# A change to a kernel

A Trainium2 kernel in raw Bass. Each change is traced through the code before it is run; then its result is given, and at the end why.

## The inputs

From the reference program:

~~~python
D_MODEL = 1024
BATCH = 1
SEQ = 1024
DEPTH = 1
DEC_BATCH = 8
DEC_SEQ = 4
PAST_LEN = 8192
PAGE_SIZE = 128
CONV_WIDTH = D_MODEL
CONV_K = 3
GDN_HEADS = 8
GDN_DK = 128
GDN_DV = 128
GDN_CONV_K = 4
GDN_CHUNK = 64
GDN_QK = GDN_HEADS * GDN_DK
GDN_V = GDN_HEADS * GDN_DV
GDN_CONV_CH = 2 * GDN_QK + GDN_V
MEM_TOKENS = 256
MEM_HEADS = 4
MEM_HEAD_DIM = D_MODEL // MEM_HEADS
MEM_Q = MEM_HEADS * MEM_HEAD_DIM
PEER_HEADS = 8
PEER_N_KEYS = 128
PEER_N_EXPERTS = PEER_N_KEYS * PEER_N_KEYS
PEER_D_KEY = 256
PEER_D_HALF = PEER_D_KEY // 2
PEER_TOPK = 16
PEER_BLOCK = 256
N_BRANCHES = 3
EPS = 1e-6
SPLITS = (CONV_WIDTH, CONV_WIDTH, CONV_WIDTH,
          GDN_QK, GDN_QK, GDN_V, GDN_V, GDN_HEADS, GDN_HEADS,
          MEM_Q, N_BRANCHES * D_MODEL)
IN_COLS = 3 * CONV_WIDTH + 2 * GDN_QK + 2 * GDN_V + 2 * GDN_HEADS + MEM_Q + N_BRANCHES * D_MODEL
kernel_name = 'hybrid_conv_gdn_mem_peer_step'
~~~

The reference program's inputs, by name, type and shape:

~~~text
x_prompt: float32 [1, 1024, 1024]
x_sample: float32 [8, 4, 1024]
mem_prompt: float32 [1, 256, 1024]
cache_mem_k: float32 [1, 8, 256, 4, 256]
cache_mem_v: float32 [1, 8, 256, 4, 256]
state_conv: float32 [1, 8, 2, 1024]
state_gdn_conv: float32 [1, 8, 3, 3072]
state_gdn: float32 [1, 8, 8, 128, 128]
norm_mix_g: float32 [1, 1024]
w_in: float32 [1, 1024, 11280]
conv_w: float32 [1, 3, 1024]
gdn_conv_w: float32 [1, 4, 3072]
gdn_a_log: float32 [1, 8]
gdn_dt_bias: float32 [1, 8]
gdn_norm_g: float32 [1, 128]
mem_norm_g: float32 [1, 1024]
w_mem_kv: float32 [1, 1024, 2048]
w_br_conv: float32 [1, 1024, 1024]
w_br_gdn: float32 [1, 1024, 1024]
w_br_mem: float32 [1, 1024, 1024]
w_out: float32 [1, 1024, 1024]
norm_ffn_g: float32 [1, 1024]
peer_w_q: float32 [1, 1024, 2048]
peer_sub_keys: float32 [1, 2, 8, 128, 128]
peer_u: float32 [1, 16384, 1024]
peer_v: float32 [1, 16384, 1024]
final_norm_g: float32 [1024]
~~~

## The kernel

This version passes the check below. Parts that the changes do not touch are left out, as marked.

~~~python
import math
from contextlib import ExitStack
import concourse.bass as bass
from concourse import mybir
P = 128
F32 = mybir.dt.float32
F32R = mybir.dt.float32r
I32 = mybir.dt.int32
U32 = mybir.dt.uint32
ALU = mybir.AluOpType
ACT = mybir.ActivationFunctionType
X = mybir.AxisListType.X
ds = bass.ds
D = 1024
KT = D // P
TP = 1024
NB, TS = 8, 4
# ... lines 18 to 21 left out
NT = 9
CK, GK = 3, 4
H = 8
M = 256
MT = M // P
MH = 4
TOPK = 16
# ... lines 29 to 43 left out
class Weights:
    def __init__(self, nc, ctx, name, slots_of=None):
        def sem(n):
            return nc.alloc_semaphore(f"{name}_{n}")
# ... lines 48 to 56 left out
    def allocate(self, nc, ctx, name):
        self.raw = ctx.enter_context(nc.sbuf_tensor(name + "_raw", [P, 2, KT, P], F32))
        self.high = [ctx.enter_context(nc.sbuf_tensor(f"{name}_high{s}", [P, KT, P], F32R)) for s in range(2)]
        self.low = [ctx.enter_context(nc.sbuf_tensor(f"{name}_low{s}", [P, KT, P], F32R)) for s in range(2)]
def load_weights(sp, wt, dram, column, w, s, first=False):
# ... lines 62 to 86 left out
class Steps:
    def __init__(self, eng, sem, base=0):
        self.eng, self.sem, self.base, self.n = eng, sem, base, 0
    def did(self, instruction):
        instruction.then_inc(self.sem, 1)
        self.n += 1
# ... lines 93 to 102 left out
def start_up(nc, k, io, tmp, xT, high, low, wt, w_ab, w_ab_high, w_ab_low, kT, v_rows, mem_flat):
    tiles = 2 * KT
# ... lines 105 to 107 left out
    place = {item: j for j, item in enumerate(items)}
# ... lines 109 to 111 left out
    with ExitStack() as ctx:
        def sb(name, shape):
            return ctx.enter_context(nc.sbuf_tensor("su_" + name, shape, F32))
        def sem(name):
            return nc.alloc_semaphore("su_" + name)
# ... lines 117 to 131 left out
        turned, mem_kept, x_kept, x_saved = sem("turned"), sem("mem_kept"), sem("x_kept"), sem("x_saved")
# ... lines 133 to 144 left out
        def slot_free(sp, kind, t):
            if kind in ("mem", "x"):
                sp.wait_ge(turned, 2 * t + 2 + (2 * MT if kind == "x" else 0))
# ... lines 148 to 152 left out
        def _(sp):
            for j, (kind, t) in enumerate(items):
# ... lines 155 to 164 left out
                elif kind == "rows_a":
                    sp.dma_start(dst[0:A_TAP, :], io["state_conv"].rearrange("b t c -> (b t) c")).then_inc(landed[s], 16)
                    sp.dma_start(dst[A_TAP:A_GAIN, :], io["conv_w"]).then_inc(landed[s], 16)
                    for n, name in enumerate(("norm_mix_g", "norm_ffn_g", "final_norm_g", "mem_norm_g")):
# ... lines 169 to 191 left out
        def _(pool):
            pool.memset(k["ident"][:, :], 0.0).then_inc(filled, 1)
            pool.memset(k["ones"][:, :], 1.0).then_inc(filled, 1)
            pool.wait_ge(filled, 1)
            pool.affine_select(out=k["ident"][:, :], in_=k["ident"][:, :], compare_op=ALU.not_equal, fill=1.0,
# ... lines 197 to 217 left out
        def _(pe):
# ... lines 219 to 225 left out
            def turn(kind, t):
                arrive(kind, t)
                size = P if kind == "mem" else x_size[t]
                for half in range(2):
                    q = 2 * t + half + (0 if kind == "mem" else 2 * MT)
                    bank_free(q)
                    for c in range(4):
                        at = (4 * half + c) * P
                        last = pe.transpose(ps_t[:, q % 3, c * P:c * P + size], slot(kind, t)[0:size, at:at + P],
                                            k["ident"][0:size, 0:size])
                    last.then_inc(turned, 1)
            def turn_channels(g):
                kind, t, rows = ("rows_a", 0, A_ROWS) if g == 0 else ("rows_g", g - 1, G_ROWS)
                arrive(kind, t)
                for c in range(KT):
                    last = pe.transpose(ps_r[:, g % 2, 32 * c:32 * c + rows], slot(kind, t)[0:rows, c * P:(c + 1) * P],
                                        k["ident"][0:rows, 0:rows])
# ... lines 243 to 263 left out
            def turn_kv(t):
# ... lines 265 to 270 left out
                for m in range(MT):
                    last = pe.transpose(ps_r[:, t % 2, m * P:(m + 1) * P], src[:, m * P:(m + 1) * P], k["ident"][:, :])
# ... lines 273 to 308 left out
        def _(act):
            def keep_x(t):
                for half in range(2):
                    q = 2 * MT + 2 * t + half
                    act.wait_ge(turned, q + 1)
# ... lines 314 to 377 left out
        def _(dve):
# ... lines 379 to 407 left out
            for q in range(2 * MT):
                dve.wait_ge(turned, q + 1)
# ... lines 410 to 456 left out
def project_in(nc, k, io, tmp, high, low, wt, w_ab_high, w_ab_low):
    starts, total = {}, 0
    for name, tiles, _ in RUNS:
# ... lines 460 to 463 left out
    with ExitStack() as ctx:
        def sb(name, shape, dt=F32):
            return ctx.enter_context(nc.sbuf_tensor(name, shape, dt))
        def sem(name):
            return nc.alloc_semaphore(name)
        ps = ctx.enter_context(nc.psum_tensor("p_in", [P, 2, 4, 512], F32))
# ... lines 470 to 514 left out
        def _(pe):
# ... lines 516 to 530 left out
            for t in range(NT):
                last = pe.transpose(ps[:, 1, 3, t * 2 * H:(t + 1) * 2 * H], ab[:, t * P:(t + 1) * P],
                                    k["ident"][0:2 * H, 0:2 * H])
# ... lines 534 to 540 left out
            for q in range(8):
# ... lines 542 to 544 left out
                for t in range(4):
# ... lines 546 to 548 left out
                    last = pe.transpose(ps[0:rows, 0, 3, t * P:(t + 1) * P], src, k["ident"][:, :])
                last.then_inc(states_turned, 1)
        @block.scalar
        def _(act):
# ... lines 553 to 558 left out
            def conv_turn(i, first=False):
                for v in range(2):
                    if not first:
                        act.wait_ge(convolved, 2 * i + v - 1)
                    for j, dst in enumerate((gate_u, gate_b, gate_c)):
# ... lines 564 to 603 left out
        def _(dve):
# ... lines 605 to 611 left out
            own.did(dve.tensor_copy(ab_rows[:, :, :], ps[:, 1, 3, 0:NT * 2 * H].rearrange("p (t c) -> p t c", c=2 * H)))
            own.wait()
            bias = k["dt_bias"][:, :].unsqueeze(1).broadcast_to([P, NT, H])
            own.did(dve.tensor_tensor(soft[:, 0, :, :], ab_rows[:, :, 0:H], bias, ALU.add))
            own.wait()
            own.did(dve.tensor_scalar(soft[:, 2, :, :], soft[:, 0, :, :], 0.0, None, ALU.max))
            own.wait()
            own.did(dve.scalar_tensor_tensor(out=soft[:, 1, :, :], in0=soft[:, 2, :, :], scalar=2.0,
# ... lines 620 to 622 left out
            own.did(dve.tensor_tensor(soft[:, 3, :, :], soft[:, 1, :, :], soft[:, 2, :, :], ALU.add))
            own.wait()
            rate = k["a_log"][:, :].unsqueeze(1).broadcast_to([P, NT, H])
            own.did(dve.tensor_tensor(soft[:, 0, :, :], soft[:, 3, :, :], rate, ALU.mult))
            own.wait()
            dve.tensor_scalar(k["glog"][:, :, :], soft[:, 0, :, :], -1.0, None, ALU.mult)
            def taps(own, s, kk):
# ... lines 630 to 632 left out
                for j in range(kk):
# ... lines 634 to 637 left out
                    else:
                        own.wait()
                        dve.scalar_tensor_tensor(out=conv_out[:, s, 0:TP], in0=a, scalar=tap,
                                                 in1=conv_out[:, s, 0:TP], op0=ALU.mult, op1=ALU.add)
                        last = dve.scalar_tensor_tensor(out=out_s, in0=b, scalar=tap, in1=out_s,
                                                        op0=ALU.mult, op1=ALU.add)
                    if j < kk - 1:
                        own.did(last)
                return last
            def load_taps(own, s, c, chan, state, kk):
                own.did(dve.tensor_copy(conv_in_s[:, s, :, GK - kk:GK - 1],
                                        chan[:, ds(c, 1), 0:state].rearrange("p o (b t) -> p (o b) t", t=kk - 1)))
                own.did(dve.tensor_copy(tap_now[:, s:s + 1, 0:kk], chan[:, ds(c, 1), state:state + kk]))
# ... lines 651 to 654 left out
            def conv_turn(i, first=False):
                for v in range(2):
# ... lines 657 to 660 left out
                    own.did(dve.tensor_tensor(conv_in_s[:, v, :, GK - 1:GK - 1 + TS],
# ... lines 662 to 664 left out
                    own.did(keep_state(v, 2 * i + v, new_a, CK))
                    own.did(taps(own, v, CK))
# ... lines 667 to 674 left out
            def qkv_turn(i, first=False):
                for s in range(2):
# ... lines 677 to 682 left out
                    own.did(keep_state(s, 2 * i + s, new_g, GK))
# ... lines 684 to 700 left out
def attend(nc, k, io, tmp, kT, v_rows, q, qs, q_in, qs_in):
    tiles = TP // P
    R = MH * TS
    with ExitStack() as ctx:
        def sb(name, shape, dt=F32):
            return ctx.enter_context(nc.sbuf_tensor("at_" + name, shape, dt))
        def sem(name):
            return nc.alloc_semaphore("at_" + name)
# ... lines 709 to 714 left out
        keysT = sb("keysT", [P, 2, KT, M])
# ... lines 716 to 723 left out
        scored, topped, biased, raised, inverted, normed, turned, kept, summed, out_kept = (
            sem(n) for n in ("scored", "topped", "biased", "raised", "inverted", "normed", "turned", "kept", "summed", "out_kept"))
# ... lines 726 to 739 left out
        def keys_half(g):
            return keysT[:, (g // 4) % 2, 4 * (g % 2):4 * (g % 2) + 4, (g // 2 % 2) * P:(g // 2 % 2 + 1) * P]
# ... lines 742 to 756 left out
        def _(pool):
# ... lines 758 to 760 left out
            for b in range(NB):
                for h in range(MH):
                    row = b * R + h * TS
                    last = pool.tensor_copy(qpad[:, b, 2 * h:2 * h + 2, row:row + TS], qs[:, 2 * h:2 * h + 2, b * TS:(b + 1) * TS])
# ... lines 765 to 772 left out
        def _(pe):
# ... lines 774 to 782 left out
            def turn(t):
# ... lines 784 to 786 left out
                for b in range(MH * MT):
                    last = pe.transpose(probs_turned[:, b, :], probs[:, t % 2, b // MT, (b % MT) * P:(b % MT + 1) * P], k["ident"][:, :])
                last.then_inc(turned, 1)
# ... lines 790 to 798 left out
            def turn_keys(b):
# ... lines 800 to 802 left out
                for g in range(4 * b, 4 * b + 4):
                    if g >= 4:
                        pe.wait_ge(s_kept_dve if g % 2 else s_kept_act, (g - 4) // 2 + 1)
                    for c in range(4):
                        at = (4 * (g % 2) + c) * P
                        last = pe.transpose(keys_bank(g)[:, c, :], cache[:, b, g // 2 % 2, at:at + P], k["ident"][:, :])
                    last.then_inc(s_turned, 1)
            def sample_scores(b):
# ... lines 811 to 813 left out
                for c in range(KT):
                    last = pe.matmul(s_scores, qpad[:, b, c, :], keysT[:, b % 2, c, :],
# ... lines 816 to 832 left out
            for m in range(MT):
                last = pe.transpose(keys_bank(0)[:, m, :], s_probs[:, m * P:(m + 1) * P], k["ident"][:, :])
# ... lines 835 to 845 left out
            for c in range(KT):
                last = pe.transpose(s_columns[:, c, :], s_rows[:, c * P:(c + 1) * P], k["ident"][:, :])
            last.then_inc(rows_turned, 1)
        @block.scalar
        def _(act):
# ... lines 851 to 859 left out
            def keep(t):
                act.wait_ge(turned, t + 1)
# ... lines 862 to 885 left out
        def _(dve):
            def find_top(t):
                dve.wait_ge(scored, t + 1)
                dve.reduce_max(top[:, t % 2, :], scores_of(t), X).then_inc(topped, 1)
# ... lines 890 to 921 left out
            dve.reduce_max(s_top[:, :], s_scores, X).then_inc(soft, 1)
# ... lines 923 to 940 left out
def over_heads(mask, heads=HG):
    return mask.unsqueeze(1).broadcast_to([mask.shape[0], heads, mask.shape[1]])
def over_columns(values, columns=P):
    return values.unsqueeze(2).broadcast_to([values.shape[0], values.shape[1], columns])
def gates_and_samples(nc, k, io, tmp, high, low, wt, w0, q, qs, q_in, qs_in):
    tiles = 3 * KT
# ... lines 947 to 951 left out
    with ExitStack() as ctx:
        def sb(name, shape, dt=F32):
            return ctx.enter_context(nc.sbuf_tensor("gs_" + name, shape, dt))
        def sem(name):
            return nc.alloc_semaphore("gs_" + name)
# ... lines 957 to 959 left out
        upto, after = sb("upto", [NS, NS]), sb("after", [NS, NS])
# ... lines 961 to 978 left out
        ps = ctx.enter_context(nc.psum_tensor("gs_ps", [P, 4, 512], F32))
# ... lines 980 to 984 left out
        cut, gates_made, summed, raised, weighed, beta_made = (
            sem(n) for n in ("cut", "gates_made", "summed", "raised", "weighed", "beta_made"))
# ... lines 987 to 1016 left out
        def _(pool):
# ... lines 1018 to 1025 left out
            def pad_queries(hf):
                if hf:
                    pool.wait_ge(state_done, hf)
                pool.tensor_tensor(wq[:, :, :, 1, :], qkv[:, 0, hf * HS:(hf + 1) * HS, :].unsqueeze(2).broadcast_to([P, HS, NB, NS]),
                                   seq_mask[:, :, :].unsqueeze(1).broadcast_to([P, HS, NB, NS]), ALU.mult).then_inc(q_padded, 1)
# ... lines 1031 to 1039 left out
            for n, s in enumerate(LEVELS[0:2]):
# ... lines 1041 to 1060 left out
        def _(pe):
# ... lines 1062 to 1078 left out
            def turn(out, src, n):
                for h in range(HS):
                    last = pe.transpose(out[:, h, :], src[:, h, :], k["ident"][0:n, 0:n])
# ... lines 1082 to 1243 left out
        def _(dve):
            dve.tensor_tensor(upto[:, :], k["upto"][0:NS, 0:NS], k["same_seq"][:, :], ALU.mult).then_inc(cut, 1)
            dve.tensor_tensor(after[:, :], k["after"][0:NS, 0:NS], k["same_seq"][:, :], ALU.mult).then_inc(cut, 1)
# ... lines 1247 to 1261 left out
            def half(hf):
# ... lines 1263 to 1274 left out
                dve.tensor_tensor(inv[:, :, :], over_heads(k["ident"][0:NS, 0:NS], HS), Lm[:, 0, :, :], ALU.subtract).then_inc(inv_made, 1)
                dve.wait_ge(mask_turned, hf + 1)
                dve.tensor_tensor(invT[:, :, :], over_heads(k["ident"][0:NS, 0:NS], HS), small(0, 0), ALU.subtract).then_inc(invT_made, 1)
# ... lines 1278 to 1289 left out
                dve.tensor_tensor(wq[:, :, :, 0, :], small(3, 0, P).unsqueeze(2).broadcast_to([P, HS, NB, NS]),
                                  seq_mask[:, :, :].unsqueeze(1).broadcast_to([P, HS, NB, NS]), ALU.mult).then_inc(w_kept, 1)
# ... lines 1292 to 1299 left out
                dve.tensor_tensor(o[:, :, :], wide(2), o_state[:, :, :], ALU.add).then_inc(o_made, 1)
# ... lines 1301 to 1317 left out
                for h in range(HS):
# ... lines 1319 to 1321 left out
                    for part in range(2):
                        bs = slice(part * NB // 2, (part + 1) * NB // 2)
                        src = ps[:, 2 * (h % 2) + part, :].rearrange("p (b e) -> p b e", e=P)
                        dve.tensor_tensor(S[:, bs, h, :], S[:, bs, h, :], src, ALU.add).then_inc(S_added, 1)
# ... lines 1326 to 1330 left out
def delta_prompt(nc, k, io, tmp, first, first_in, wt):
# ... lines 1332 to 1335 left out
    with ExitStack() as ctx:
        def sb(name, columns=P):
            return [ctx.enter_context(nc.sbuf_tensor(f"dp_{name}{g}", [P, HG, columns], F32)) for g in range(2)]
        def sem(name):
            return nc.alloc_semaphore("dp_" + name)
# ... lines 1341 to 1351 left out
        R = sb("R", HALF)
# ... lines 1353 to 1420 left out
        def _(pe):
# ... lines 1422 to 1425 left out
            def turn(out, src):
                for h in range(HG):
                    last = pe.transpose(out[:, h, :], src[:, h, :], k["ident"][:, :])
# ... lines 1429 to 1529 left out
            for n, mask in enumerate(("upto", "after", "ones")):
                last = pe.matmul(totals[:, n, :], k[mask][:, :], k["glog"][:, :, :], start=True, stop=True)
            last.then_inc(m["totalled"], 1)
            for step in (sum_q, sum_k, differences):
                for g in range(2):
                    step(g, g)
# ... lines 1536 to 1631 left out
        def _(pool):
# ... lines 1633 to 1640 left out
                pool.tensor_tensor(weight[g][:, :, :], over_heads(k["after"][:, :]), over_columns(beta), ALU.mult).then_inc(m["weighted"], 1)
# ... lines 1642 to 1677 left out
            for n, s in enumerate(LEVELS):
# ... lines 1679 to 1701 left out
        def _(dve):
# ... lines 1703 to 1726 left out
            def keep_couple(t, lv, g):
                dve.wait_ge(m["r_done"], level_at(t, lv - 1, g, NL - 1))
                mask = sibling[:, lv, :].unsqueeze(1).broadcast_to([P, HG, HALF])
# ... lines 1730 to 1748 left out
            def add_up(t, g):
# ... lines 1750 to 1752 left out
                dve.tensor_tensor(S_of(g), S_of(g), B(g, 3), ALU.add).then_inc(m["S_ready"], 1)
                dve.wait_ge(m["o_part"], n + 1)
                dve.wait_ge(m["intra_done"], n + 1)
                dve.tensor_tensor(o[g][:, :, :], o_state[g][:, :, :], B(g, 2), ALU.add).then_inc(m["o_ready"], 1)
            def chunk_turn(t, s, z_in, kind=None):
# ... lines 1758 to 1766 left out
                for g in range(2):
                    dve.wait_ge(m["hot_made"], 2 * t + g + 1)
                    dve.tensor_tensor(inv[g][:, :, :], over_heads(k["ident"][:, :]), inv[g][:, :, :], ALU.subtract).then_inc(m["inv_made"], 1)
# ... lines 1770 to 1859 left out
def multiply_by_rows(pe, wt, high, low, banks, s, cut=None, row_done=None):
# ... lines 1861 to 1872 left out
def merge_branches(nc, k, io, tmp, raw, first_in, high, low, wt, wt_next, gain):
# ... lines 1874 to 1876 left out
    with ExitStack() as ctx:
        def sb(name, shape, dt=F32):
            return ctx.enter_context(nc.sbuf_tensor("mb_" + name, shape, dt))
        def sem(name):
            return nc.alloc_semaphore("mb_" + name)
        ps = ctx.enter_context(nc.psum_tensor("mb_ps", [P, 2, 4, 512], F32))
# ... lines 1883 to 1904 left out
        def _(sp):
# ... lines 1906 to 1909 left out
            for st, (_, name) in enumerate(stages):
# ... lines 1911 to 2076 left out
        def _(dve):
# ... lines 2078 to 2082 left out
            def weigh(st, i, s):
# ... lines 2084 to 2091 left out
                if st:
                    dve.wait_ge(gated, w + 1)
                    dve.tensor_tensor(merged[:, ds(c, 1), :], merged[:, ds(c, 1), :], part[:, s:s + 1, :], ALU.add).then_inc(merged_done, 1)
            def weigh_last():
# ... lines 2096 to 2098 left out
                for n in range(NCH):
# ... lines 2100 to 2102 left out
                    dve.tensor_tensor(at, at, part[:, 1, chunk(n)], ALU.add).then_inc(last_merged, 1)
# ... lines 2104 to 2140 left out
            for u in range(units):
                n, c, w = unit(u)
                dve.wait_ge(wt.product_done, w + 1)
                dve.tensor_tensor(x2T[:, c, chunk(n)], ps[:, u % 2, n, 0:CH], raw[:, c, chunk(n)], ALU.add).then_inc(gated, 1)
# ... lines 2145 to 2158 left out
G = 3
GT = G * P
ND = N - GT
# ... lines 2162 to 2164 left out
HEAD_TILES = 4
ROUTE_TILES = HEAD_TILES * H + 4
SPREAD_TILES = 28
STASHED = ROUTE_TILES + SPREAD_TILES
TOP_A, TOP_B = 4, 4
assert (TOP_A + 1) * (TOP_B + 1) > TOPK
WIDE = TOP_A * TOPK
PAIRS = WIDE + (TOPK - TOP_A) * TOP_B
# ... lines 2173 to 2182 left out
        def sb(name, shape, dt=F32):
            return ctx.enter_context(nc.sbuf_tensor("ea_" + name, shape, dt))
        def sem(name):
            return nc.alloc_semaphore("ea_" + name)
# ... lines 2187 to 2197 left out
        def sb(name, shape, dt=F32):
            return ctx.enter_context(nc.sbuf_tensor("gt_" + name, shape, dt))
# ... lines 2200 to 2207 left out
def gather(pool, table, index, t, slot, row, landed):
    pool.indirect_dma_start(row, None, table, bass.IndirectOffsetOnAxis(ap=index[:, t, slot:slot + 1], axis=0)).then_inc(landed, 16)
def load_u(eng, acts, io, e, s, cut=None):
# ... lines 2211 to 2215 left out
    load_u(eng, acts, io, e, s, cut=e - 1)
# ... lines 2217 to 2230 left out
        act.wait_ge(acts.chunk_done, DC * (e - 1))
    act.copy(acts.uT_high[s][:, :, :], acts.u_raw[:, s, :].rearrange("p (k c) -> p k c", c=P)).then_inc(acts.uT_high_made, 1)
def gelu_chunk(act, acts, tmp, e, nth, s, n, first=False):
    if n == 0 and not first:
        act.wait_ge(acts.stored[s], 16 * nth)
    act.wait_ge(acts.chunk_done, DC * e + n + 1)
    act.activation(acts.coef[:, s, part_of(n)], acts.banks[:, n, 0:CD], ACT.Gelu).then_inc(acts.chunk_kept, 1)
    if n == DC - 1:
        act.wait_ge(acts.chunk_kept, DC * e + n + 1)
        act.dma_start(tmp["acts"][ds(e, 1), :, :].rearrange("o p n -> p (o n)"), acts.coef[:, s, :]).then_inc(acts.stored[s], 16)
def cut_u(dve, acts, e, s):
    dve.wait_ge(acts.uT_high_made, e + 1)
    dve.tensor_tensor(acts.uT_low[s][:, :, :], acts.u_raw[:, s, :].rearrange("p (k c) -> p k c", c=P),
                      acts.uT_high[s][:, :, :].bitcast(F32), ALU.subtract).then_inc(acts.uT_low_made, 1)
def top_experts(nc, k, io, tmp, high, low, room, picks, wt, acts, gt):
    HK = H * TOPK
    TK = NT * TOPK
    tiles = 2 * KT
    with ExitStack() as ctx:
        def sb(name, shape, dt=F32):
            return ctx.enter_context(nc.sbuf_tensor("tk_" + name, shape, dt))
        def sem(name):
# ... lines 2253 to 2269 stand in the diff
        cand_rest = rest[:, :, 0:PAIRS]
        sums = sb("sums", [P, NT, TOPK])
        sums_at = sb("sums_at", [P, NT, TOPK], U32)
        rank_i = sb("rank_i", [P, 2, TK], U32)
        rank_f = sb("rank_f", [P, 4, TK])
        rank = sb("rank", [P, 2, TK])
        is_rank = [picks[:, p * TK * TOPK:(p + 1) * TK * TOPK].rearrange("q (t a) -> q t a", a=TOPK) for p in range(2)]
        chosen = picks[:, 0:3 * (NT - G) * P].rearrange("q (n t) -> q n t", n=3)
        shifted, total, inv = sb("shifted", [P, NT, TOPK]), sb("total", [P, NT]), sb("inv", [P, NT])
        step, passed, ranked, picked0, picked1, shifted_done, raised, rows_turned, rows_kept = (
            sem(n) for n in ("step", "passed", "ranked", "picked0", "picked1", "shifted_done", "raised", "rows_turned", "rows_kept"))
        weighted, folded = sem("weighted"), sem("folded")
        prod_done, prod_kept, h_turned, h_kept = sem("prod_done"), sem("prod_kept"), sem("h_turned"), sem("h_kept")
        steps = 2 * 4 + 11 + 3
        block = ctx.enter_context(nc.Block())
        @block.sync
# ... lines 2286 to 2295 stand in the diff
                for u in range(2):
                    w = 2 * i + u
                    sp.wait_ge(wt.low_made, w - 1)
                    pass_waits(sp, acts.u_passed)
                    sp.dma_start(wt.raw[:, u, :, :], io["peer_w_q"][:, ds(w * P, P)].rearrange("(k p) c -> p k c", p=P)).then_inc(wt.landed[u], 16)
                    for s in range(2):
                        next_u(sp, acts, io, HEAD_TILES * i + 2 * u + s, s)
            for e in range(HEAD_TILES * H, ROUTE_TILES + 2):
                next_u(sp, acts, io, e, e % 2)
        def row(h, n):
            return rows[:, :, n:n + 1, ds(h * TOPK, TOPK)].rearrange("p t o k -> p t (o k)")
        def pick_keys(pool, h):
            for p, picked in enumerate((picked0, picked1)):
                v = is_rank[p].rearrange("p (t k) a -> p t k a", t=NT)
                keys_of = where[p][:, :, :].unsqueeze(2).broadcast_to([P, NT, TOPK, TOPK])
                pool.wait_ge(ranked, 2 * h + p + 1)
                pool.tensor_tensor(v, v, keys_of, ALU.mult).then_inc(weighted, 1)
                pool.wait_ge(weighted, 2 * h + p + 1)
                for n, half in enumerate((8, 4, 2)):
                    pass_waits(pool, passed)
                    pool.tensor_tensor(is_rank[p][:, :, 0:half], is_rank[p][:, :, 0:half], is_rank[p][:, :, half:2 * half], ALU.add).then_inc(folded, 1)
                    pool.wait_ge(folded, 6 * h + 3 * p + n + 1)
# ... lines 2318 to 2329 stand in the diff
            pool.wait_ge(prod_done, NCH * (w - 1))
            pass_waits(pool, wt.passed)
            pool.tensor_copy(wt.high[u][:, :, :], wt.raw[:, u, :, :]).then_inc(wt.high_made, 1)
            pool.wait_ge(wt.high_made, w + 1)
            pool.tensor_tensor(wt.low[u][:, :, :], wt.raw[:, u, :, :], wt.high[u][:, :, :].bitcast(F32),
                               ALU.subtract).then_inc(wt.low_made, 1)
        @block.gpsimd
        def _(pool):
            for s in range(2):
                pool.memset(qT[s][:, N:NT * P], 0.0).then_inc(padded, 1)
            cut_queries(pool, 1, 0)
            with pool.Fori(1, H - 1) as i:
                cut_queries(pool, i, 1)
                cut_queries(pool, i + 1, 0)
                pick_keys(pool, i - 1)
            cut_queries(pool, H - 1, 1)
            pick_keys(pool, H - 2)
            pick_last(pool)
        def score_bank(t):
            return ps[:, t // 4, (t % 4) * P:(t % 4 + 1) * P]
        @block.tensor
        def _(pe):
            def product(i, u, first=False):
# ... lines 2353 to 2359 left out
                            last = pe.matmul(prod[:, n, 0:CH], a[:, kk, :], b[:, kk, chunk(n)],
                                             start=(kk == 0 and a is wt.high[u] and b is high),
                                             stop=(kk == KT - 1 and a is wt.low[u]))
                    last.then_inc(prod_done, 1)
            def scores(i, u, first=False):
                w = 2 * i + u
                pe.wait_ge(prod_kept, NCH * (w + 1))
                if not first:
                    pe.wait_ge(score_kept, w)
                for t in range(NT):
                    last = pe.matmul(score_bank(t), qT[u][:, t * P:(t + 1) * P],
                                     keysT[:, ds(w, 1), :].rearrange("p o k -> p (o k)"), start=True, stop=True)
                last.then_inc(scored, 1)
            def act_tiles(i, u, first=False):
                for s in range(2):
                    for n in range(DC):
                        act_chunk(pe, acts, high, low, HEAD_TILES * i + 2 * u + s, s, n, first=first and s == 0)
            def turn_h(t):
                if t:
                    pe.wait_ge(h_kept, t)
                for c in range(KT):
                    for of in (high, low):
                        last = pe.matmul(prod[:, c // 4, c % 4 * P:(c % 4 + 1) * P], of[:, c, t * P:(t + 1) * P].bitcast(F32),
# ... lines 2383 to 2396 stand in the diff
            with pe.Fori(1, H) as i:
                product(i, 0)
                scores(i - 1, 1)
                act_tiles(i, 0)
                product(i, 1)
                scores(i, 0)
                act_tiles(i, 1)
            scores(H - 1, 1)
            for e in range(HEAD_TILES * H, ROUTE_TILES):
                for n in range(DC):
                    act_chunk(pe, acts, high, low, e, e % 2, n)
# ... lines 2408 to 2414 stand in the diff
                for n in range(3):
                    last = pe.transpose(ps[:, t % 2, n * P:(n + 1) * P], rows[:, t, n, :], k["ident"][:, :])
                last.then_inc(rows_turned, 1)
        @block.scalar
        def _(act):
            def keep_scores(w, s, first=False):
                act.wait_ge(scored, w + 1)
                if not first:
                    act.wait_ge(found, w - 1)
                for b in range(2):
                    act.copy(score[s][:, 4 * b:4 * b + 4, :], ps[:, b, :].rearrange("p (t k) -> p t k", k=P))
                act.copy(score[s][:, NT - 1, :], score_bank(NT - 1)).then_inc(score_kept, 1)
            def keep_q(i, u):
                for n in range(NCH):
                    act.wait_ge(prod_done, NCH * (2 * i + u) + n + 1)
                    act.copy(qT[u][:, chunk(n)], prod[:, n, 0:CH]).then_inc(prod_kept, 1)
            def raise_sums(h):
                act.wait_ge(shifted_done, h + 1)
                act.activation(shifted[:, :, :], shifted[:, :, :], ACT.Exp).then_inc(raised, 1)
            def raise_second(i, u, first=False):
                e = HEAD_TILES * i + 2 * u + 1
                raise_u(act, acts, e, HEAD_TILES // 2 * i + u, 1, first=first)
# ... lines 2437 to 2453 left out
            keep_q(1, 0)
            keep_scores(1, 1, first=True)
            act_tiles(1, 0)
            raise_second(1, 1)
            keep_q(1, 1)
            keep_scores(2, 0)
            act_tiles(1, 1)
            raise_sums(0)
            with act.Fori(2, H) as i:
                raise_second(i, 0)
                keep_q(i, 0)
                keep_scores(2 * i - 1, 1)
                act_tiles(i, 0)
                raise_second(i, 1)
                keep_q(i, 1)
                keep_scores(2 * i, 0)
                act_tiles(i, 1)
                raise_sums(i - 1)
            raise_second(H, 0)
            keep_scores(tiles - 1, 1)
            for e in range(HEAD_TILES * H, ROUTE_TILES):
                if e > HEAD_TILES * H:
                    raise_u(act, acts, e + 1, (e + 1) // 2, (e + 1) % 2)
                for n in range(DC):
                    gelu_chunk(act, acts, tmp, e, e // 2, e % 2, n)
                if e == ROUTE_TILES - 2:
                    raise_sums(H - 1)
            for t in range(G):
                act.wait_ge(h_turned, t + 1)
                act.copy(gt.h_row[t], prod[:, 0:2, :].rearrange("p b (c n) -> p (b c) n", n=P)).then_inc(h_kept, 1)
            for t in range(G, NT):
                act.wait_ge(rows_turned, t - G + 1)
                act.copy(chosen[:, :, (t - G) * P:(t - G + 1) * P], ps[:, t % 2, 0:3 * P].rearrange("p (n c) -> p n c", n=3)).then_inc(rows_kept, 1)
# ... lines 2487 to 2495 stand in the diff
                w = 2 * h + s
                dve.wait_ge(score_kept, w + 1)
                pass_waits(dve, passed)
                for t in range(NT):
                    last = dve.max(out=top[s][:, t, 0:8], in_=score[s][:, t, :])
                own.did(last)
                own.wait()
                pass_waits(dve, passed)
                for t in range(NT):
                    dve.max_index(out=at[s][:, t, 0:8], in_max=top[s][:, t, 0:8], in_values=score[s][:, t, :])
                    last = dve.match_replace(out=rest[:, t, :], in_to_replace=top[s][:, t, 0:8],
                                             in_values=score[s][:, t, :], imm_value=LOWEST)
                own.did(last)
                if between:
                    between()
                own.wait()
                pass_waits(dve, passed)
                for t in range(NT):
                    last = dve.max(out=top[s][:, t, 8:16], in_=rest[:, t, :])
                own.did(last)
                own.wait()
                pass_waits(dve, passed)
                for t in range(NT):
                    last = dve.max_index(out=at[s][:, t, 8:16], in_max=top[s][:, t, 8:16], in_values=rest[:, t, :])
                last.then_inc(found, 1)
                if not first:
                    dve.wait_ge((picked0, picked1)[s], h)
                dve.wait_ge(found, w + 1)
                own.did(dve.tensor_copy(where[s][:, :, :], at[s][:, :, :]))
            def select(h, own, between=None, first=False):
                for a0, a1, nb, at0 in ((0, TOP_A, TOPK, 0), (TOP_A, TOPK, TOP_B, WIDE)):
                    one = top[0][:, :, a0:a1].unsqueeze(3).broadcast_to([P, NT, a1 - a0, nb])
                    two = top[1][:, :, 0:nb].unsqueeze(2).broadcast_to([P, NT, a1 - a0, nb])
                    pairs = cand[:, :, at0:at0 + (a1 - a0) * nb].rearrange("p t (a b) -> p t a b", b=nb)
                    last = dve.tensor_tensor(pairs, one, two, ALU.add)
                own.did(last)
# ... lines 2532 to 2535 left out
                own.did(last)
# ... lines 2537 to 2542 left out
                own.did(last)
                if between:
                    between()
# ... lines 2546 to 2549 left out
                own.did(last)
                own.wait()
                dve.tensor_tensor(shifted[:, :, :], sums[:, :, :], over_columns(sums[:, :, 0], TOPK), ALU.subtract).then_inc(shifted_done, 1)
                for t in range(NT):
                    last = dve.max_index(out=sums_at[:, t, 8:16], in_max=sums[:, t, 8:16], in_values=cand_rest[:, t, :])
                own.did(last)
# ... lines 2556 to 2558 left out
                own.did(dve.tensor_scalar(rank_i[:, 1, :], flat_at, 2, None, ALU.logical_shift_right))
                own.wait()
                dve.tensor_copy(rank_f[:, 2, :], flat_at)
                own.did(dve.tensor_copy(rank_f[:, 0:2, :], rank_i[:, :, :]))
                own.wait()
                own.did(dve.scalar_tensor_tensor(out=rank[:, 0, :], in0=rank_f[:, 1, :], scalar=float(TOP_A - WIDE // TOP_B),
                                                 in1=rank_f[:, 0, :], op0=ALU.add, op1=ALU.max))
                own.wait()
                own.did(dve.tensor_scalar(rank_f[:, 3, :], rank[:, 0, :], float(TOP_B), float(WIDE - TOP_A * TOP_B), ALU.mult, ALU.add))
                own.wait()
                own.did(dve.scalar_tensor_tensor(out=rank_f[:, 3, :], in0=rank[:, 0, :], scalar=float(TOPK), in1=rank_f[:, 3, :],
                                                 op0=ALU.mult, op1=ALU.min))
                own.wait()
                own.did(dve.tensor_tensor(rank[:, 1, :], rank_f[:, 2, :], rank_f[:, 3, :], ALU.subtract))
                own.wait()
                ranks = k["iota"][:, 0:TOPK]
                for p in range(2):
                    if not first:
                        dve.wait_ge((picked0, picked1)[p], h)
                        pass_waits(dve, passed)
                    dve.tensor_tensor(is_rank[p], over_heads(ranks, TK), over_columns(rank[:, p, :], TOPK), ALU.is_equal).then_inc(ranked, 1)
            def weigh(h, own):
                dve.wait_ge(raised, h + 1)
                own.did(dve.tensor_reduce(total[:, :], shifted[:, :, :], X, ALU.add))
                own.wait()
                own.did(dve.reciprocal(inv[:, :], total[:, :]))
                own.wait()
# ... lines 2586 to 2595 stand in the diff
                                                 in1=rows[:, 0:G, 1, :], op0=ALU.mult, op1=ALU.add))
                own.wait()
                dve.tensor_copy(gt.index[:, :, :], rows[:, 0:G, 0, :])
            def even_tiles(h):
                for s in range(2):
                    cut_u(dve, acts, HEAD_TILES * (h + 1) + s, s)
            def odd_tile(h, s):
                cut_u(dve, acts, HEAD_TILES * (h + 1) + 2 + s, s)
            def head(h, first=False):
                own = Steps(dve, step, h * steps - 3)
                if first:
                    own = Steps(dve, step)
                search(h, 0, own, first, between=lambda: even_tiles(h))
                search(h, 1, own, first, between=lambda: odd_tile(h, 0))
                odd_tile(h, 1)
                if not first:
                    weigh(h - 1, own)
                select(h, own, first=first)
                assert own.n == steps - (3 if first else 0), own.n
            head(0, first=True)
            with dve.Fori(1, H - 1) as h:
                head(h)
            h = H - 1
            own = Steps(dve, step, h * steps - 3)
# ... lines 2620 to 2630 stand in the diff
def spread_gates(nc, k, io, tmp, high, low, room, picks, wt, acts, gt):
    UN = 4
    BT = GATE_BLOCK
    blocks = ND // BT
    units = 2 * BT // UN
    rounds = blocks // 2
    TILES = SPREAD_TILES // rounds
    SLOTS = 3
    RING = 3
    MORE = P % rounds
    DOTS = P // rounds
    FIRST = DOTS + MORE
    assert blocks * BT == ND and TILES * rounds == SPREAD_TILES and DOTS % RING == 0
    per_chunk = units // (TILES * DC)
    with ExitStack() as ctx:
        def sb(name, shape, dt=F32):
            return ctx.enter_context(nc.sbuf_tensor("sg_" + name, shape, dt))
        def sem(name):
            return nc.alloc_semaphore("sg_" + name)
        keys = [wt.raw[:, s, :, :].rearrange("q (n u) c -> q n u c", n=2) for s in range(2)] + [sb("keys", [P, 2, UN, P])[:, :, :, :]]
        free = room[:, :, :].rearrange("q c n -> q (c n)")
        out = [free[:, 0:P * BT].rearrange("q (i n) -> q i n", i=P), sb("out1", [P, P, BT])[:, :, :]]
        row = [free[:, P * BT + r * D:P * BT + (r + 1) * D] for r in range(2)] + [picks[:, 3 * (NT - G) * P:3 * (NT - G) * P + D]]
        dots = sb("dots", [P, FIRST])
        ps = ctx.enter_context(nc.psum_tensor("sg_ps", [P, SLOTS, UN, P], F32))
# ... lines 2656 to 2663 left out
        def tile_of(i, j):
            return ROUTE_TILES + TILES * i + j, ROUTE_TILES // 2 + TILES // 2 * i + j // 2, j % 2
# ... lines 2666 to 2669 left out
        def _(pool):
            def gather_next(slot):
                gather(pool, io["peer_u"], gt.index, SUMMED, slot, row[slot % RING], landed[slot % RING])
            for slot in range(RING):
                gather_next(slot)
            for i in range(rounds):
                base = FIRST + DOTS * (i - 1) if i else 0
                for r in range(units):
                    at = (i * units + r) * UN
                    first_key = keys[r % SLOTS][:, 0, :, :]
# ... lines 2680 to 2686 left out
        def _(dve):
            def dot(i, m, first):
# ... lines 2689 to 2693 left out
                u_row = row[r].rearrange("p (c n) -> p c n", n=P)
                dve.tensor_tensor_reduce(out=u_row, in0=u_row, in1=h_row[:, :].rearrange("p (c n) -> p c n", n=P), scale=1.0, scalar=0.0,
                                         op0=ALU.mult, op1=ALU.add, accum_out=dots[:, m:m + 1]).then_inc(row_used, 1)
            def round_of(i, first=False):
# ... lines 2698 to 2701 left out
                for r in range(units):
# ... lines 2703 to 2706 left out
                    all_keys = k["iota"][:, :].unsqueeze(1).unsqueeze(1).broadcast_to([P, 2, UN, P])
                    own_keys = now[:, :, at:at + UN].unsqueeze(3).broadcast_to([P, 2, UN, P])
                    dve.tensor_tensor(keys[s], all_keys, own_keys, ALU.is_equal).then_inc(hot_made, 1)
# ... lines 2710 to 2725 left out
        def _(pe):
            def unit(i, r, first=False):
# ... lines 2728 to 2731 left out
                for u in range(UN):
                    last = pe.matmul(ps[:, s, u, :], keys[s][:, 1, u, :], keys[s][:, 0, u, :], start=True, stop=True)
# ... lines 2734 to 2768 left out
        def _(sp):
            sp.dma_start(gt.x2T, tmp["x2T"][:, :, 0:GT]).then_inc(x2_in, 16)
            with sp.Fori(0, rounds) as i:
                for bs in range(2):
                    for j in range(TILES // 2 * bs, TILES // 2 * bs + TILES // 2):
                        next_u(sp, acts, io, ROUTE_TILES + 2 + TILES * i + j, j % 2)
# ... lines 2775 to 2779 left out
def experts(nc, k, io, tmp, high, low, yT, acts, wt, gt):
# ... lines 2781 to 2789 left out
    with ExitStack() as ctx:
        def sb(name, shape, dt=F32):
            return ctx.enter_context(nc.sbuf_tensor("ex_" + name, shape, dt))
        def sem(name):
            return nc.alloc_semaphore("ex_" + name)
# ... lines 2795 to 2804 left out
        row = [flat[:, KT * ND + r * D:KT * ND + (r + 1) * D] for r in range(3)] + [acts.u_raw[:, s, :] for s in range(2)]
# ... lines 2806 to 2820 left out
        out_rows, out_gain, out_squares = row[0:3], row[3], row[4]
# ... lines 2822 to 2897 left out
        def _(pool):
            def gather_row(g, m):
# ... lines 2900 to 2908 left out
                gather(pool, table, gt.index, t, EACH * g + j, row[nth % RING], row_in[nth % RING])
# ... lines 2910 to 2913 left out
        def _(pe):
# ... lines 2915 to 2917 left out
            def turn_x2(t):
                for c in range(KT):
                    last = pe.transpose(out_banks[t][:, c, :], gt.x2T[:, c, t * P:(t + 1) * P], k["ident"][:, :])
                last.then_inc(x2_turned, 1)
            def values(g, first=False):
# ... lines 2923 to 2927 left out
                for c in range(KT):
# ... lines 2929 to 2933 left out
                    for x, (v_high, v_low, c_high, c_low) in enumerate(tiles):
# ... lines 2935 to 2943 left out
            def turn_out(q):
                n, c = q // KT, q % KT
                pe.wait_ge(summed, KT * turns + q + 1)
                for j in range(3):
# ... lines 2948 to 2950 left out
                    last = pe.transpose(out_banks[j][0:out_size[j], c, :], sumT[:, c, at:at + out_size[j]], k["ident"][:, :])
# ... lines 2952 to 3058 left out
        def _(dve):
# ... lines 3060 to 3084 left out
            def sum_up(g, c):
                dve.wait_ge(multiplied, KT * g + c + 1)
                at = sumT[:, c, :].rearrange("p (n m) -> p n m", n=DC)
                dve.tensor_tensor(at, at, ps_y[:, c % 3, :, 0:CD], ALU.add).then_inc(summed, 1)
            def take_row(g, m):
                r = m % RING
                dve.wait_ge(row_in[r], 16 * (ROWS // RING * g + m // RING) + 16)
                of = row[r].rearrange("p (c n) -> p c n", n=P)
                if m < U_ROWS:
                    t, j = m // EACH, m % EACH
                    dve.tensor_tensor_reduce(out=of, in0=of, in1=gt.h_row[t], scale=1.0, scalar=0.0, op0=ALU.mult, op1=ALU.add,
                                             accum_out=dots[:, t, j:j + 1]).then_inc(row_used, 1)
                else:
# ... lines 3098 to 3100 left out
                    dve.scalar_tensor_tensor(out=gt.sum_row[t], in0=of, scalar=coefs[:, t, j:j + 1], in1=gt.sum_row[t],
                                             op0=ALU.mult, op1=ALU.add).then_inc(row_used, 1)
# ... lines 3103 to 3178 left out
            def sum_last(n, c):
# ... lines 3180 to 3182 left out
                dve.tensor_tensor(at, at, last_bank(q), ALU.add).then_inc(summed, 1)
# ... lines 3184 to 3200 left out
SHAPES = dict(
# ... lines 3202 to 3206 left out
    peer_w_q=(D, 2 * D), peer_sub_keys=(2, H, P, P), peer_u=(NE, D), peer_uT=(NE // P, P, D), peer_v=(NE, D), final_norm_g=(1, D))
# ... lines 3208 to 3211 left out
def build(nc, io):
# ... lines 3213 to 3217 left out
    with ExitStack() as ctx:
        def sb(name, shape, dt=F32):
            return ctx.enter_context(nc.sbuf_tensor(name, shape, dt))
        k = dict(ones=sb("ones", [P, P]), eps=sb("eps", [P, 1]), ident=sb("ident", [P, P]),
                 iota_i=sb("iota_i", [P, P], I32), iota=sb("iota", [P, P]), upto=sb("upto", [P, P]),
                 after=sb("after", [P, P]), same_seq=sb("same_seq", [NS, NS]), chan_a=sb("chan_a", [P, KT, 32]),
# ... lines 3224 to 3247 left out
        with nc.cleanup_on_exit(), nc.sbuf_tensor("yT", [P, KT, N], F32) as yT:
            with ExitStack() as streams:
# ... lines 3250 to 3256 left out
                with nc.cleanup_on_exit(), ExitStack() as part:
# ... lines 3258 to 3262 left out
                    with nc.sbuf_tensor("picks", [P, 2 * NT * TOPK * TOPK], F32) as picks:
# ... lines 3264 to 3274 left out
    io, arrays = {}, {}
    for name, shape in SHAPES.items():
        arrays["in_" + name] = _np.ascontiguousarray(_np.reshape(named[name], shape))
        io[name] = nc.dram_tensor("in_" + name, shape, F32, kind="ExternalInput").ap()
    for name, shape in OUTS.items():
        io[name] = nc.dram_tensor(name, shape, F32, kind="ExternalOutput").ap()
# ... lines 3281 to 3287 left out
~~~

## The check

Each version is built for the chip and then run in the instruction-level simulator with its race detector on. The run must end, and the outputs must be finite and agree with the reference within bounds. A version can fail by a data race, a semaphore race, a deadlock, NaN or inf, wrong values, a read of memory that it has not written, or a refusal by the build. The simulator fills memory that was never written with NaN and refuses most reads of bytes that still belong to an earlier tile.

## Change 1, to the kernel above

~~~diff
--- before.py
+++ after.py
@@ -2253,17 +2253,17 @@
             return nc.alloc_semaphore("tk_" + name)
         ps = ctx.enter_context(nc.psum_tensor("tk_ps", [P, 3, 512], F32))
         prod = ctx.enter_context(nc.psum_tensor("tk_prod", [P, NCH, 512], F32))
-        keys = sb("keys", [P, 2, P])
         keysT = sb("keysT", [P, tiles, P])
         qT = [sb(f"qT{s}", [P, NT * P]) for s in range(2)]
         free = room[:, :, :].rearrange("q c n -> q (c n)")
         score = [free[:, s * NT * P:(s + 1) * NT * P].rearrange("q (t c) -> q t c", t=NT) for s in range(2)]
         rest = free[:, 2 * NT * P:3 * NT * P].rearrange("q (t c) -> q t c", t=NT)
         rows = free[:, 3 * NT * P:6 * NT * P].rearrange("q (t n c) -> q t n c", t=NT, n=3)
+        keys = free[:, 3 * NT * P:3 * NT * P + tiles * P].rearrange("q (h s c) -> q h s c", s=2, c=P)
         cand = free[:, 6 * NT * P:6 * NT * P + NT * PAIRS].rearrange("q (t c) -> q t c", t=NT)
         top = [sb(f"top{s}", [P, NT, TOPK]) for s in range(2)]
         at = [sb(f"at{s}", [P, NT, TOPK], U32) for s in range(2)]
-        keys_in = [sem("keys_in0"), sem("keys_in1")]
+        keys_in = sem("keys_in")
         turned, keysT_kept, padded = sem("turned"), sem("keysT_kept"), sem("padded")
         scored, score_kept, found = (sem(n) for n in ("scored", "score_kept", "found"))
         where = [sb(f"where{s}", [P, NT, TOPK]) for s in range(2)]
@@ -2286,10 +2286,8 @@
         def _(sp):
             for s in range(2):
                 load_u(sp, acts, io, s, s)
-            for w in range(tiles):
-                if w >= 2:
-                    sp.wait_ge(turned, w - 1)
-                sp.dma_start(keys[:, w % 2, :], io["peer_sub_keys"][w % 2, w // 2]).then_inc(keys_in[w % 2], 16)
+            for s in range(2):
+                sp.dma_start(keys[:, :, s, :], io["peer_sub_keys"][s].rearrange("h k d -> k h d")).then_inc(keys_in, 16)
             for s in range(2):
                 next_u(sp, acts, io, 2 + s, s)
             with sp.Fori(1, tiles // 2) as i:
@@ -2318,12 +2316,9 @@
                 pass_waits(pool, passed)
                 pool.tensor_tensor(row(h, p), v[:, :, :, 0], v[:, :, :, 1], ALU.add).then_inc(picked, 1)
         def pick_last(pool):
-            h = H - 1
-            for p, picked in enumerate((picked0, picked1)):
-                v = is_rank[p].rearrange("p (t k) a -> p t k a", t=NT)
-                keys_of = where[p][:, :, :].unsqueeze(2).broadcast_to([P, NT, TOPK, TOPK])
-                pool.wait_ge(ranked, 2 * h + p + 1)
-                pool.tensor_tensor(v, v, keys_of, ALU.mult).then_inc(picked, 1)
+            pool.wait_ge(ranked, 2 * (H - 1) + 1)
+            v = is_rank[0].rearrange("p (t k) a -> p t k a", t=NT)
+            pool.tensor_tensor(v, v, where[0][:, :, :].unsqueeze(2).broadcast_to([P, NT, TOPK, TOPK]), ALU.mult).then_inc(picked0, 1)
         def cut_queries(pool, i, u):
             w = 2 * i + u
             pool.wait_ge(wt.landed[u], 16 * i + 16)
@@ -2383,14 +2378,16 @@
                                          k["ident"][:, :], start=of is high, stop=of is low)
                 last.then_inc(h_turned, 1)
             product(0, 0, first=True)
-            for w in range(tiles):
-                pe.wait_ge(keys_in[w % 2], 16 * (w // 2 + 1))
-                if w >= 2:
-                    pe.wait_ge(keysT_kept, w - 1)
-                pe.transpose(ps[:, w % 2, 0:P], keys[:, w % 2, :], k["ident"][:, :]).then_inc(turned, 1)
+            pe.wait_ge(keys_in, 32)
+            for b in range(tiles // 4):
+                if b >= 3:
+                    pe.wait_ge(keysT_kept, b - 2)
+                for w in range(4 * b, 4 * b + 4):
+                    last = pe.transpose(ps[:, b % 3, w % 4 * P:(w % 4 + 1) * P], keys[:, w // 2, w % 2, :], k["ident"][:, :])
+                last.then_inc(turned, 1)
             act_tiles(0, 0, first=True)
             product(0, 1)
-            pe.wait_ge(keysT_kept, tiles)
+            pe.wait_ge(keysT_kept, tiles // 4)
             pe.wait_ge(padded, 2)
             scores(0, 0, first=True)
             act_tiles(0, 1)
@@ -2408,7 +2405,7 @@
             for t in range(G):
                 turn_h(t)
             pe.wait_ge(score_kept, tiles)
-            pe.wait_ge(step, H * steps + 2)
+            pe.wait_ge(step, H * steps + 3)
             for t in range(G, NT):
                 if t >= G + 2:
                     pe.wait_ge(rows_kept, t - G - 1)
@@ -2487,9 +2484,9 @@
         @block.vector
         def _(dve):
             cut_u(dve, acts, 0, 0)
-            for w in range(tiles):
-                dve.wait_ge(turned, w + 1)
-                dve.tensor_copy(keysT[:, w, :], ps[:, w % 2, 0:P]).then_inc(keysT_kept, 1)
+            for b in range(tiles // 4):
+                dve.wait_ge(turned, b + 1)
+                dve.tensor_copy(keysT[:, 4 * b:4 * b + 4, :], ps[:, b % 3, :].rearrange("q (w c) -> q w c", w=4)).then_inc(keysT_kept, 1)
             for e in range(1, HEAD_TILES):
                 cut_u(dve, acts, e, e % 2)
             def search(h, s, own, first=False, between=None):
@@ -2586,10 +2583,13 @@
                 own.did(dve.tensor_tensor(row(h, 2), shifted[:, :, :], over_columns(inv[:, :], TOPK), ALU.mult))
             def finish_last(own):
                 h = H - 1
+                v = [is_rank[p].rearrange("p (t k) a -> p t k a", t=NT) for p in range(2)]
+                dve.wait_ge(ranked, 2 * h + 2)
+                own.did(dve.tensor_tensor(v[1], v[1], where[1][:, :, :].unsqueeze(2).broadcast_to([P, NT, TOPK, TOPK]), ALU.mult))
                 weigh(h, own)
-                for p, picked in enumerate((picked0, picked1)):
-                    dve.wait_ge(picked, h + 1)
-                    own.did(dve.tensor_reduce(row(h, p), is_rank[p].rearrange("p (t k) a -> p t k a", t=NT), X, ALU.add))
+                own.did(dve.tensor_reduce(row(h, 1), v[1], X, ALU.add))
+                dve.wait_ge(picked0, h + 1)
+                own.did(dve.tensor_reduce(row(h, 0), v[0], X, ALU.add))
                 own.wait()
                 dve.tensor_copy(gt.gate[:, :, :], rows[:, 0:G, 2, :])
                 own.did(dve.scalar_tensor_tensor(out=rows[:, 0:G, 0, :], in0=rows[:, 0:G, 0, :], scalar=float(P),
@@ -2620,11 +2620,11 @@
             def next_tile(n):
                 cut_u(dve, acts, HEAD_TILES * H + n, n % 2)
             search(h, 0, own, between=lambda: next_tile(0))
-            search(h, 1, own, between=lambda: next_tile(1))
-            next_tile(2)
+            next_tile(1)
+            search(h, 1, own, between=lambda: next_tile(2))
+            next_tile(3)
             weigh(h - 1, own)
-            select(h, own, between=lambda: next_tile(3))
-            next_tile(4)
+            select(h, own, between=lambda: next_tile(4))
             own = Steps(dve, step, H * steps - 3)
             finish_last(own)
 GATE_BLOCK = 48
~~~

### Trace

1. The hunks, in order.
   - `keys` moves from its own buffer to floats 3456..5503 of `room`, inside the span of `rows`. `keys_in` becomes one semaphore.
   - SP issues two key DMAs of [128, 8, 128] and drops its `turned` waits.
   - `pick_last` keeps only p = 0. Its p = 1 product and the last `picked1` increment go.
   - PE turns four keys per bank of `tk_ps`, with four `turned` increments. The wait becomes `keysT_kept >= 4`.
   - PE waits for `step >= H*steps+3` where it had +2.
   - DVE copies four keys at a time into `keysT`.
   - `finish_last` makes the p = 1 product on DVE and reorders the reductions.
   - In the last head, `next_tile(1..4)` each move earlier.

2. Are the keys written in full before PE reads them, at the right index? The destination `keys[:, :, s, :]` has shape [128, 8, 128], and the source `"h k d -> k h d"` has the same shape. The two DMAs (s = 0, 1) cover all 2048 floats. PE reads `keys[:, w // 2, w % 2, :]`: w = 0 gives h0,s0, w = 7 gives h3,s1, w = 15 gives h7,s1. The old source was `[w % 2, w // 2]`, the same pair. Two DMAs raise `keys_in` to 32, and PE waits for exactly 32. The Trainium skill's DMA page warns that intermediate counts on a shared semaphore prove nothing; the full total of both transfers does. Closed by `pe.wait_ge(keys_in, 32)`.

3. Can `rows` be overwritten while `keys` is still read? The first writer is `row(0, p)` in `pick_keys(pool, 0)`, behind `ranked >= 1`. DVE increments `ranked` in `select(0)`, after waiting for `turned` 1 to 4 in its own program, so all sixteen transposes are complete by then. The DVE writes to `row(h, 2)` come later still. `score`, `rest` and `cand` lie outside 3456..5503. Closed.

4. PSUM: b = 0, 1, 2 go to banks 0, 1, 2. b = 3 goes to bank 0 and waits for `keysT_kept >= 1`, so DVE has finished its read of bank 0. The output is 4*128 = 512 fp32, one bank. The DVE copy of b = 3 fills `keysT[:, 12:16]`. The later scores wait for `keysT_kept >= 4`. Closed.

5. `pick_last` waits for `ranked >= 15`. Seven heads give 14, and p = 0 of head 7 gives 15, so `is_rank[0]` is ready. `picked1` ends at 7; in head 7 the printed waits ask for `(picked0, picked1)[p] >= 7`. `finish_last` asks only for `picked0 >= 8`. No printed wait needs `picked1` at 8. Closed.

6. `finish_last` counts: the base is H*steps-3. The new order is product (1), three of `weigh` (4), reduction of `v[1]` (5), reduction of `v[0]` (6). The sixth raises `step` to H*steps+3, PE's new threshold. The seventh increment sits behind `own.wait()`. The `v[1]` product precedes `own.wait()` inside `weigh`, so its reduction reads finished data. `chosen` spans floats 0..2303, all of `is_rank[0]`; ACT writes it after `rows_turned`, hence after step 6. The operands are SBUF, legal on DVE. Closed.

7. The moved tiles: `next_tile(n)` runs `cut_u` for e = 32+n, and `cut_u` begins with `dve.wait_ge(acts.uT_high_made, e + 1)`. ACT makes the high parts at the end in this order: `raise_second(H, 0)` is e = 4*8+1 = 33; `keep_scores(15, 1)`; loop e = 32 runs the gelu chunks; e = 33 does `raise_u` of 34 and gelu 33; e = 34 does `raise_u` of 35, gelu 34, then `raise_sums(H - 1)` since 34 = ROUTE_TILES-2 (ROUTE_TILES = 4*8+4 = 36); e = 35 does `raise_u` of 36.

8. Does `next_tile(1)` before `search(h, 1)` block? It needs tile 33, raised before `keep_scores(15, 1)`. That needs tile 31 finished, and tile 31's cut belongs to head 6. No cycle. `next_tile(2)` inside `search(7, 1)` needs tile 34, raised after gelu 32. Gelu 32 needs PE's tile 32, whose cut is `next_tile(0)`, already issued. `search(7, 1)` itself needs `score_kept >= 16`, which ACT gives before the loop. No cycle. `next_tile(3)` needs tile 35, raised at e = 34 after gelu 33; the cut of 33 is done. No cycle.

9. Does `next_tile(4)` as `between` of `select(7)` block? It waits for `uT_high_made >= 37`, that is tile 36, raised on ACT at e = 35. Before that, in ACT's program, stands `raise_sums(7)`, which does `act.wait_ge(shifted_done, h + 1)`, that is `shifted_done >= 8`. In `select`, `if between: between()` comes ahead of `dve.tensor_tensor(shifted[:, :, :], ...).then_inc(shifted_done, 1)`. The eighth `shifted_done` is the one of `select(7)`, since heads 0..6 give only 7.

10. Is there another source for either count? The printed increment of `uT_high_made` is the ACT copy at the end of the raising code, one per tile, and the printed raising sequence 33, 34, 35, 36 puts 36 last. `shifted_done` is incremented only in `select`. So DVE waits in `between` for ACT's tile 36, while ACT waits in `raise_sums(7)` for DVE's eighth `shifted_done`. Each queue runs in program order, so neither passes. Before the change, `between` was `next_tile(3)` = tile 35, raised ahead of `raise_sums(7)`, and `next_tile(4)` followed `select`; the cycle was absent.

11. PE then stands at its wait for `step`, and the run cannot end. The key loading, the bank rotation, the step count and the split of the last pick all close. The cycle of step 9 holds on every schedule, and no earlier fault was found, so the forecast is a deadlock in the last head.

Verdict before the run: it deadlocks (chance of passing: 3 in 100).

### Result

The version deadlocked.

~~~text
DeadlockException: Deadlock detected!
simulate(): machine quiescent with 43 timeline(s) still parked — deadlock:
  core 0 I-13667: parked on SemWait { wait: SyncWait { sync_type: semaphore, id: 160, ant_name: Some("tk_ranked"), wait_mode: sem_ge_imm, wait_value: Some(15), wait_reg: None }, receive_overhead_ns: 35 }
  core 0 I-14742: parked on SemWait { wait: SyncWait { sync_type: semaphore, id: 172, ant_name: Some("tk_h_kept"), wait_mode: sem_ge_imm, wait_value: Some(1), wait_reg: None }, receive_overhead_ns: 29 }
  core 0 I-15112: parked on SemWait { wait: SyncWait { sync_type: semaphore, id: 163, ant_name: Some("tk_shifted_done"), wait_mode: sem_ge_imm, wait_value: Some(8), wait_reg: None }, receive_overhead_ns: 8 }
[cut]
~~~

## Trying a fix

Step 9 found it. `tk_shifted_done` 8 is ACT in `raise_sums(7)`, `tk_ranked` 15 is Pool in `pick_last`, and `tk_h_kept` 1 is PE in `turn_h(1)`. DVE's own line is not among those printed; the message is cut. Tile 36's cut must follow `select(7)`.

~~~diff
--- before.py
+++ after.py
@@ -2625,5 +2625,6 @@
             next_tile(3)
             weigh(h - 1, own)
-            select(h, own, between=lambda: next_tile(4))
+            select(h, own)
+            next_tile(4)
             own = Steps(dve, step, H * steps - 3)
             finish_last(own)
~~~

DVE now gives the eighth `shifted_done` before it waits for tile 36, so ACT passes `raise_sums(7)` and raises that tile. `head` already calls `select` without `between`, and `cut_u` adds nothing to `step`, so the counts stand. Tiles 33 to 35 are raised before `raise_sums(7)` and keep their earlier cuts. The remaining risk is a fault in `finish_last` or later, which the deadlock hid; its printed waits and its six steps close. Chance of passing: 90 in 100.

The patched version passed the check.

The run confirms that the last head ends and the outputs agree; the patched version was not run on a chip. The patch cures the fault. It gives up only the earlier cut of tile 36, whose place before `select`'s second half is lost. "must follow `select(7)`" is stricter than the cycle asks: with ACT's order as it is, the wait for tile 36 need only come after the eighth `shifted_done` increment. ACT's order of `raise_sums(H - 1)` and tile 36's raise is the other place to mend. "its six steps" counts those ahead of `own.wait()`; `finish_last` prints a seventh `own.did`.

## Why change 1 failed

Each queue runs in program order, so a wait moved earlier on DVE can also hold back every increment that it now precedes. Before the change, `between` was `next_tile(3)`, whose tile ACT raises ahead of `raise_sums(H - 1)`.

A chip would likely hang too (not run): the Trainium skill's PSUM page calls the ScalarE and VectorE queues strict FIFO, and its page on hangs names unsatisfiable semaphore waits as a cause.

The trace in hindsight. The forecast was right, and steps 7, 9 and 10 decide the case and hold.

Step 11 is false in "PE then stands at its wait for `step`". PE is parked in `turn_h(1)`, ahead of its `score_kept` and `step` waits, because ACT reaches its `h_row` copies only after the loop.

Steps 2 to 6 are supported by the patched version, which keeps those edits, though none of them was tested alone.

To carry over. When a change moves a wait earlier on one engine, list what the producing engine does before that increment, and check that none of it waits, directly or through another engine, on work the moved wait now precedes; the rule comes from each queue running in program order.
